# A change to a kernel

A Trainium2 kernel in Tile. Each change is traced through the code before it is run; then its result is given, and at the end why.

## The inputs

From the reference program:

~~~python
D_MODEL = 1024
BATCH = 1
SEQ = 256
DEPTH = 2
CONV_WIDTH = D_MODEL
CONV_TAPS = 3
RWKV_HEAD_DIM = 64
RWKV_WIDTH = D_MODEL
RWKV_HEADS = RWKV_WIDTH // RWKV_HEAD_DIM
RWKV_DECAY_LORA = max(32, int(round(1.8 * D_MODEL ** 0.5 / 32)) * 32)
RWKV_AAA_LORA = max(32, int(round(1.8 * D_MODEL ** 0.5 / 32)) * 32)
RWKV_MV_LORA = max(32, int(round(1.3 * D_MODEL ** 0.5 / 32)) * 32)
RWKV_GATE_LORA = max(32, int(round(0.6 * D_MODEL ** 0.8 / 32)) * 32)
RWKV_GN_EPS = 1e-5 * RWKV_HEAD_DIM
RWKV_COLS = 3 * RWKV_WIDTH + RWKV_DECAY_LORA + RWKV_AAA_LORA + RWKV_GATE_LORA
DILATED_GROUPS = ((128, 1), (512, 4), (2048, 16))
N_DIL_GROUPS = len(DILATED_GROUPS)
ATTN_HEADS_PER_GROUP = 8
ATTN_HEAD_DIM = 64
ATTN_WIDTH = N_DIL_GROUPS * ATTN_HEADS_PER_GROUP * ATTN_HEAD_DIM
ATTN_OUT_WIDTH = ATTN_HEADS_PER_GROUP * ATTN_HEAD_DIM
ATTN_BLOCK = 128
ROT_DIM = ATTN_HEAD_DIM // 4
ROPE_THETA = 500000.0
N_EXPERTS = 16
N_EXPERT_GROUPS = 4
TOP_K = 2
LN_EPS = 1e-5
~~~

The reference program's inputs, by name, type and shape:

~~~text
x: float32 [1, 256, 1024]
positions: int32 [1, 256]
ln_in_g: float32 [1024]
ln_in_b: float32 [1024]
w_in: float32 [2, 1024, 14112]
conv_w: float32 [2, 3, 1024]
rwkv_mu: float32 [2, 3360]
rwkv_w0: float32 [2, 1024]
rwkv_w2: float32 [2, 64, 1024]
rwkv_a0: float32 [2, 1024]
rwkv_a2: float32 [2, 64, 1024]
rwkv_g2: float32 [2, 160, 1024]
rwkv_v0: float32 [1, 1024]
rwkv_v1: float32 [1, 1024, 32]
rwkv_v2: float32 [1, 32, 1024]
rwkv_k_k: float32 [2, 1024]
rwkv_k_a: float32 [2, 1024]
rwkv_r_k: float32 [2, 16, 64]
rwkv_lnx_g: float32 [2, 1024]
rwkv_lnx_b: float32 [2, 1024]
p_a: float32 [2, 1024, 1024]
p_b: float32 [2, 1024, 1024]
p_c: float32 [2, 512, 1024]
w_o: float32 [2, 1024, 1024]
ln1_g: float32 [2, 1024]
ln1_b: float32 [2, 1024]
w_router: float32 [1024, 16]
router_bias: float32 [16]
w_gate: float32 [2, 16, 1024, 512]
w_up: float32 [2, 16, 1024, 512]
w_down: float32 [2, 16, 512, 1024]
ln2_g: float32 [2, 1024]
ln2_b: float32 [2, 1024]
~~~

## The kernel

This version passes the check below. Parts that the changes do not touch are left out, as marked.

~~~python
import math
import numpy as np
import concourse.bass as bass
import concourse.tile as tile
from concourse import mybir
F32 = mybir.dt.float32
F32R = mybir.dt.float32r
I32 = mybir.dt.int32
AF = mybir.ActivationFunctionType
ALU = mybir.AluOpType
AX = mybir.AxisListType
PSUM = bass.MemoryType.PSUM
D = 1024
S = 256
DEPTH = 2
KC = D // 128
NE = 16
CAP = 64
ALPHA = (2 * DEPTH) ** 0.25
LN_EPS = 1e-5
GN_EPS = 1e-5 * 64
C_DECAY = math.exp(-0.5)
GROUPS = ((128, 1), (512, 4), (2048, 16))
NEG = -1e30
FAR = 10000.0
O_GATE, O_CONV, O_RWKV, O_ATTN = 0, 3072, 6144, 9504
def _cm(v):
    return np.ascontiguousarray(v.reshape(-1, 128).T)
def _constants():
# ... lines 30 to 44 left out
    t = np.arange(64)
    out["blk"] = (p[:, None] // 64 == p[None] // 64).astype(np.float64)
    out["tri"] = (p[:, None] < p[None]).astype(np.float64)
    out["ones"] = np.ones((128, 128))
    out["alpha"] = ALPHA * np.eye(128)
    am = []
    for window, d in GROUPS:
        i = (128 + p)[:, None]
        j = np.arange(256)[None]
        ok = (j <= i) & ((i - j) % d == 0) & (i - j <= window)
        am.append(np.where(ok, 0.0, NEG))
    out["amask"] = np.concatenate(am, axis=1)
    out["place"] = np.broadcast_to(t[None] - FAR, (128, 64))
    inv = np.float32(500000.0) ** (-np.arange(0, 16, 2, dtype=np.float32) / np.float32(16))
    out["invf"] = np.broadcast_to(inv.astype(np.float64), (128, 8))
    out["before"] = np.broadcast_to(np.where(np.tril(np.ones((4, 4)), -1), -1e-37, 0.0).reshape(1, 16), (128, 16))
    mixer = ("scanm", "zmask", "lev", "eye32", "blk", "amask")
    off, cols = {}, ([], [])
    for k, v in out.items():
        i = int(k in mixer)
        off[k] = (i, sum(c.shape[1] for c in cols[i]), v.shape[1])
        cols[i].append(v.astype(np.float32))
    return off, [np.ascontiguousarray(np.concatenate(c, axis=1)) for c in cols]
_PCOLS = [("mu_r", 8), ("mu_k", 8), ("mu_v", 8), ("mu_l", 3), ("k_a", 8), ("w0", 8), ("a0", 8), ("v0", 8), ("k_k", 8),
          ("r_k", 8), ("lnx_g", 8), ("lnx_b", 8), ("conv", 24), ("lx_g", 8), ("lx_b", 8), ("l1_g", 8), ("l1_b", 8)]
_POFF = {}
# ... lines 71 to 74 left out
NPC = _n
NDV = _POFF["k_k"]
NPAR = 2 * NPC + KC * NE + NE
STAGES = [(name, j) for stages in ("wave 0", "conv 0123", "wave 1", "attn 0", "wave 2", "attn 1", "wave 3", "p_a 0123", "p_c 0123")
# ... lines 79 to 81 left out
    def wave(j):
        return [("w_in", O_RWKV + i * 1024 + 256 * j, 0) for i in range(3)]
    def attn(hh):
        return [("w_in", O_ATTN + i * 1536 + g * 512 + hh * 256, 1) for g in range(3) for i in range(3)]
    def under(name, j):
        i = 0 if name == "p_a" else 2
        return [("w_in", O_GATE + i * 1024 + 256 * j, 0), (name, 256 * j, 1 if name == "p_c" else 0)]
# ... lines 89 to 100 left out
def _layout(inp):
# ... lines 102 to 126 left out
    def tiles(w, c, rows):
        k = w.shape[0] // 128
        t = w[:, c:c + 256].reshape(k, 128, 256).transpose(1, 0, 2)
        if rows:
            return [t[:, o:o + 4].reshape(128, 1024) for o in range(0, k, 4)]
        return [t[:, :, o:o + 128].reshape(128, 1024) for o in (0, 128)]
    wm, wl = [], []
    for l in range(DEPTH):
        w = f["w_in"][l]
        src = {n: f[n][l] for n in ("w_in", "p_a", "p_b", "p_c", "w_o")}
        wm.append(np.stack([t for n, c, rows in _order() for t in tiles(src[n], c, rows)]))
        lora = np.concatenate([w[:, O_RWKV + 3072:O_RWKV + 3360], f["rwkv_v1"][max(l - 1, 0)]], axis=1)
        wl.append(np.concatenate([lora[:, a:b].reshape(KC, 128, b - a).transpose(1, 0, 2).reshape(128, KC * (b - a))
                                  for a, b in ((0, 128), (128, 208), (208, 320))], axis=1))
    arr["wm"] = np.stack(wm)
    arr["wl"] = np.stack(wl)
    lo = np.zeros((DEPTH, 4, 128, 4, 256), np.float32)
    for l in range(DEPTH):
        for j in range(4):
            c = slice(256 * j, 256 * j + 256)
            lo[l, j, :64, 0] = f["rwkv_w2"][l][:, c]
            lo[l, j, 64:, 0] = f["rwkv_a2"][l][:, c]
# ... lines 149 to 153 left out
    for n in ("w_gate", "w_up"):
        w = f[n].reshape(DEPTH, NE, 4, 2, 128, 512).transpose(0, 1, 2, 4, 3, 5)
        we.append(w.reshape(DEPTH, NE, 4, 128, 1024))
    w = f["w_down"].reshape(DEPTH, NE, 2, 2, 128, 2, 512).transpose(0, 1, 5, 2, 4, 3, 6)
    we.append(w.reshape(DEPTH, NE, 4, 128, 1024))
    arr["we"] = np.concatenate(we, axis=2)
    arr["norms"] = np.stack([f["ln_in_g"], f["ln_in_b"]] + [f[n][l] for l in range(DEPTH)
# ... lines 161 to 163 left out
    return {k: np.ascontiguousarray(v) for k, v in arr.items()}
N4, N2, NG, NP, NZ, NSM, NSS, AHEAD, AHEAD_E, SPLIT, NM, NT = 30, 18, 10, 2, 1, 16, 2, 5, 34, 2, 14, 17
LAG = (1, 3)
class Net:
    def __init__(self, tc, ap, out, dbg=None):
        self.tc, self.nc, self.ap, self.out, self.dbg = tc, tc.nc, ap, out, dbg
        self.n = 0
    def _t(self, tag, bufs, shape, dt, name, pool=None):
        self.n += 1
        return (pool or self.sb).tile(list(shape), dt, tag=tag, bufs=bufs, name=f"{name}_{self.n}")
    def pair(self, shape, name, dt=F32):
        return [self.t4(shape, name, dt) for _ in range(2)]
    def t4(self, shape, name, dt=F32):
        return self._t("t4", N4, shape, dt, name)
    def t2(self, shape, name, dt=F32):
        return self._t("t2", N2, shape, dt, name, self.wk)
    def tg(self, shape, name, dt=F32):
        return self._t("tg", NG, shape, dt, name)
    def tp(self, shape, name):
        return self._t("tp", NP, shape, F32, name, self.wk)
    def tz(self, shape, name):
        return self._t("tz", NZ, shape, F32, name, self.wk)
    def sm(self, shape, name, dt=F32):
        return self._t("sm", NSM, shape, dt, name)
    def bank(self, name):
        self.n += 1
        return self.ps.tile([128, 512], F32, tag="b", bufs=8, name=f"{name}_{self.n}")
    def show(self, name, ap):
        if self.dbg is not None and name in self.dbg:
            for i in range(2):
                self.nc.sync.dma_start(self.dbg[name][:, i, :], ap[i])
    def c(self, name):
        i, o, w = self.coff[name]
        if i:
            return self.cstm[:, o:o + w]
        return self.cst[:, o - 128:o - 128 + w] if o else self.ident
    def pcol(self, t, l, name, j=0, w=1):
        o = l * (NDV if t is self.dv else NPC) + _POFF[name] + j
        return t[:, o:o + w]
    def rsqrt(self, v, name, tag="sm"):
        nc = self.nc
        n = v.shape[1]
        y = self._t(tag, 4 if tag == "nr" else NSM, [128, n], F32, name + "y")
        t = self.sm([128, n], name + "t")
        nc.vector.tensor_scalar(y.bitcast(I32), v.bitcast(I32), -0.5, 1597463007.0, op0=ALU.mult, op1=ALU.add)
        for _ in range(3):
            nc.vector.tensor_tensor(t, y, y, op=ALU.mult)
            nc.vector.scalar_tensor_tensor(t, t, -0.5, v, op0=ALU.mult, op1=ALU.mult)
            nc.vector.scalar_tensor_tensor(y, t, 1.5, y, op0=ALU.add, op1=ALU.mult)
        return y
    def norm_params(self, i):
        g = self.t4([128, D], "ng")
        b = self.t4([128, D], "nb")
        n = self.ap["norms"]
        self.nc.sync.dma_start(g, n[2 * i:2 * i + 1, :].to_broadcast([128, D]))
        self.nc.sync.dma_start(b, n[2 * i + 1:2 * i + 2, :].to_broadcast([128, D]))
        return g, b
    def norm_scale(self, st):
        nc = self.nc
        mv = self.sm([128, 2, 2], "mv")
        for i in range(2):
            nc.vector.bn_aggr(mv[:, i, :], st[:, i, :, :])
        v = self.sm([128, 2], "v")
        nc.vector.tensor_scalar(v, mv[:, :, 1], LN_EPS, None, op0=ALU.add)
        r = self.rsqrt(v, "ln", "nr")
        nm = self._t("nr", 4, [128, 2], F32, "nm")
        nc.vector.scalar_tensor_tensor(nm, mv[:, :, 0], -1.0, r, op0=ALU.mult, op1=ALU.mult)
        return r, nm
    def to_cm(self, src):
        for pr in range(KC // 2):
            ps = self.bank("tr")
            for cc in range(2):
                for i in range(2):
                    self.nc.tensor.transpose(ps[:, cc * 256 + i * 128:cc * 256 + i * 128 + 128],
                                             src[i][:, (2 * pr + cc) * 128:(2 * pr + cc) * 128 + 128], self.c("ident"))
            yield pr, ps.rearrange("p (c t) -> p c t", c=2)
    def hilo(self, hi, lo, src, eng=None):
        self.nc.scalar.copy(hi, src)
        (eng or self.nc.vector).tensor_tensor(lo, src, hi.bitcast(F32), op=ALU.subtract)
    def load(self, i):
        s, _, parts = self.plan[i]
        if self.mo is not None and not parts and len(self.inmo) < NM and (self.ahead < AHEAD_E or len(self.inmo) * NT <= self.int4 * NM):
            t = self._t("mo", NM, [128, s.shape[1]], F32, "mo", self.mo)
            self.inmo.add(i)
        else:
            t = self.t4([128, s.shape[1]], "raw")
            self.int4 += 1
        self.nc.sync.dma_start(t, s)
        self.loaded[i] = t
    def load_ahead(self, i, n):
        for j in range(i, min(n + self.ahead, len(self.plan))):
            if j not in self.loaded and (j < n + AHEAD or not self.plan[j][2]):
                self.load(j)
# ... lines 257 to 271 left out
    def next_raw(self):
        self.asked += 1
        return self.raw(self.asked - 1)
    def open_pool(self, name):
        p = self.tc.tile_pool(name=name, bufs=1)
        return p, p.__enter__()
    def split_ahead(self, eng=None):
        i = self.asked
        while i < len(self.plan) and not self.plan[i][2]:
            i += 1
        while len(self.pre) <= SPLIT and i + len(self.pre) < len(self.plan) and self.plan[i + len(self.pre)][2]:
            w = self.raw(i + len(self.pre))
            hi = self.t4(w.shape, "wh", F32R)
            lo = self.t4(w.shape, "wl", F32R)
            self.hilo(hi, lo, w, eng)
            self.pre.append((hi, lo))
    def next_parts(self):
        self.split_ahead()
        self.asked += 1
        return self.pre.pop(0)
    def mm3(self, out, lh, ll, rh, rl, first, last):
        nc = self.nc
        nc.tensor.matmul(out, lh, rh, start=first, stop=False)
        nc.tensor.matmul(out, lh, rl, start=False, stop=False)
        nc.tensor.matmul(out, ll, rh, start=False, stop=last)
    def dense_w(self, x, tiles=((0, 128), (0, 128))):
        xh, xl = x
# ... lines 299 to 312 left out
    def dense_t(self, x):
        xh, xl = x
        ps = [self.bank("dt") for _ in range(2)]
        for hf in range(2):
            wh, wl = self.next_parts()
            for i in range(2):
                t = slice(128 * i, 128 * i + 128)
                for kk in range(4):
                    self.mm3(ps[i][:, 0:256], xh[hf][:, kk, t], xl[hf][:, kk, t], wh[:, kk, :], wl[:, kk, :],
                             hf + kk == 0, hf + kk == 4)
                self.pump()
        return ps
    def pump(self):
        for g in list(self.chains):
            try:
                next(g)
            except StopIteration:
                self.chains.remove(g)
    def drain_attention(self):
        while any(g.__name__ == "attention" for g in self.chains):
            self.pump()
    def drain(self):
        while self.chains:
            self.pump()
    def shift(self, ps, l, mu, j, dst, m=128, nch=2):
        nc = self.nc
        for c in range(nch):
            z = ps[:m, c * 256:c * 256 + 256]
            d = dst[:m, c, :]
            nc.scalar.activation(d, z, AF.Identity, scale=self.pcol(self.dv, l, mu, j + c)[:m])
            nc.vector.scalar_tensor_tensor(d[:, 1:], z[:, 0:255], self.pcol(self.par, l, mu, j + c)[:m], d[:, 1:],
                                           op0=ALU.mult, op1=ALU.add)
    def sig(self, t):
        self.nc.vector.tensor_scalar(t, t, 0.5, 0.5, op0=ALU.mult, op1=ALU.add)
    def wave(self, l, w, r, k, v, lo, lA, lG, lV, vf, yb):
# ... lines 348 to 351 left out
        for j in range(2):
            nc.tensor.matmul(ps[:, j * 256:j * 256 + 256], lo[0:64, 0, j * 128:j * 128 + 128], lA[0:64, :], start=True, stop=True)
        pa = self.bank("pa")
        for j in range(2):
            nc.tensor.matmul(pa[:, j * 256:j * 256 + 256], lo[64:128, 0, j * 128:j * 128 + 128], lA[64:128, :], start=True, stop=True)
        yield
        sg = self.t2([128, 2, 256], "sg")
# ... lines 359 to 368 left out
        P = self.tp([128, 8, 65], "P")
        nc.gpsimd.memset(P[:, :, 0:1], 1.0)
        nc.scalar.activation(P[:, :, 1:65], cum, AF.Exp, scale=-C_DECAY)
        nc.scalar.activation(cum, cum, AF.Exp, scale=C_DECAY)
        iP = cum
        self.sig(av)
        yield
        if l:
            pv = self.bank("pv")
            for j in range(2):
                nc.tensor.matmul(pv[:, j * 256:j * 256 + 256], lo[0:32, 3, j * 128:j * 128 + 128], lV, start=True, stop=True)
            sv = self.t2([128, 2, 256], "sv")
            for j in range(2):
                nc.scalar.activation(sv[:, j, :], pv[:, j * 256:j * 256 + 256], AF.Tanh, bias=self.pcol(self.dv, l, "v0", j0 + j), scale=0.5)
            self.sig(sv)
            dv = self.t2([128, 2, 256], "dv")
            nc.sync.dma_start(dv, vf[:, j0:j0 + 2, :])
            nc.vector.tensor_tensor(dv, dv, v, op=ALU.subtract)
            nc.vector.tensor_tensor(dv, dv, sv, op=ALU.mult)
            nc.vector.tensor_tensor(v, v, dv, op=ALU.add)
            yield
        sq = self.t2([128, 2, 256], "sq")
        kk = self.t2([128, 2, 256], "kk")
        for j in range(2):
            nc.vector.tensor_scalar(kk[:, j, :], k[:, j, :], self.pcol(par, l, "k_k", j0 + j), None, op0=ALU.mult)
        nc.scalar.activation(sq, kk, AF.Square)
        f = self.t2([128, 2, 256], "f")
        for j in range(2):
            nc.vector.tensor_scalar(f[:, j, :], av[:, j, :], self.pcol(par, l, "k_a", j0 + j), self.pcol(self.dv, l, "k_a", j0 + j),
                                    op0=ALU.mult, op1=ALU.add)
        nc.vector.tensor_tensor(k, k, f, op=ALU.mult)
        yield
        ar = self.t4([128, 2, 4, 128], "ar")
        bk = self.t4([128, 2, 4, 128], "bk")
        arv = ar.rearrange("p j (c2 par) (sl t) -> p (j c2) (par sl) t", par=2, sl=2)
        bkv = bk.rearrange("p j (c2 par) (sl t) -> p (j c2) (par sl) t", par=2, sl=2)
        Pv = P.rearrange("p (jc par) t -> p jc par t", par=2)
        iPv = iP.rearrange("p (jc par) t -> p jc par t", par=2)
        def ch(t):
            return t.rearrange("p j (c2 par t) -> p (j c2) par t", par=2, t=64)
        nc.vector.tensor_tensor(bkv[:, :, 0:4:3, :], ch(k), iPv, op=ALU.mult)
        nc.vector.scalar_tensor_tensor(arv[:, :, 1:3, :], ch(kk), -1.0, Pv[:, :, :, 0:64], op0=ALU.mult, op1=ALU.mult)
        nc.vector.tensor_tensor(kk, kk, av, op=ALU.mult)
        nc.vector.tensor_tensor(bkv[:, :, 1:3, :], ch(kk), iPv, op=ALU.mult)
        yield
        nc.vector.tensor_tensor(arv[:, :, 0:4:3, :], ch(r), Pv[:, :, :, 1:65], op=ALU.mult)
        PC = self.sm([128, 2, 4], "PC")
        nc.vector.tensor_copy(PC.rearrange("p j c -> p (j c)"), P[:, :, 64])
        nb = self.bank("nb")
        for j in range(2):
            for c in range(4):
                c2, p = divmod(c, 2)
                o = (j * 2 + c2) * 2
                nc.tensor.matmul(nb[64 - 64 * p:128 - 64 * p, o:o + 2], sq[:, j, 64 * c:64 * c + 64], self.c("blk")[:, 0:128:64], start=True, stop=True)
        n2 = self.sm([128, 2, 2, 2], "n2")
        nc.vector.tensor_scalar(n2, nb[:, 0:8].rearrange("p (j c q) -> p q j c", j=2, c=2), 1e-24, None, op0=ALU.max)
        nc.vector.reciprocal(n2, n2)
        tv = self.bank("tv")
        for c2 in range(2):
            for j in range(2):
                nc.tensor.transpose(tv[:, (c2 * 2 + j) * 128:(c2 * 2 + j) * 128 + 128], v[:, j, c2 * 128:c2 * 128 + 128], self.c("ident"))
        yield
        UV = [self.t2([128, 2, 2, 2, 64], f"UV{p}") for p in range(2)]
        for p in range(2):
            h = slice(64 * p, 64 * p + 64)
            nc.scalar.copy(UV[p][h].rearrange("p a b c d -> p (a b c d)"), tv[h, :])
        for j in range(2):
            nc.vector.scalar_tensor_tensor(f[:, j, :], r[:, j, :], self.pcol(par, l, "r_k", j0 + j), k[:, j, :],
                                           op0=ALU.mult, op1=ALU.mult)
        rk = f
        for _ in range(LAG[0]):
            yield
        Z = self.tz([128, 2, 2, 4, 128], "Z")
        zm = self.c("zmask").unsqueeze(1).to_broadcast([128, 2, 256])
        for q in range(2):
            hq = slice(64 * q, 64 * q + 64)
            for j in range(2):
                zb = self.bank("zb")
                for c in range(4):
                    nc.tensor.matmul(zb[:, c * 128:c * 128 + 128], bk[hq, j, c, :], ar[hq, j, c, :], start=True, stop=True)
                nc.vector.tensor_tensor(Z[:, q, j, :, :].rearrange("p (c2 par) t -> p c2 (par t)", par=2),
                                        zb.rearrange("p (c2 t) -> p c2 t", c2=2), zm, op=ALU.mult)
                yield
        XE = self.t2([128, 2, 8, 32], "XE")
        X, E = XE[:, 0], XE[:, 1]
        Zx = Z.rearrange("p q j (c2 par) t -> p (q j c2) (par t)", par=2)
        def strict(u, a, b):
            o = (1 - u) * 128 + u * 64
            return Zx[64 * u + a:64 * u + a + 32, :, o + b:o + b + 32]
        TF = self.t2([128, 8, 64], "TF")
        nv = n2.rearrange("p q j c -> p (q j c)")
        def scaled(d, u, a, b):
            h = slice(64 * u + a, 64 * u + a + 32)
            nc.vector.tensor_tensor(d[h], strict(u, a, b), nv[h].unsqueeze(2).to_broadcast([32, 8, 32]), op=ALU.mult)
        for u in range(2):
            for a in (0, 32):
                scaled(X, u, a, a)
        yield
        bkT = self.t4([128, 2, 4, 128], "bkT")
        for j in range(2):
            tb = self.bank("tb")
            for c in range(4):
                nc.tensor.transpose(tb[:, c * 128:c * 128 + 128], bk[:, j, c, :], self.c("ident"))
            nc.scalar.copy(bkT[:, j, :, :].rearrange("p c t -> p (c t)"), tb)
        AV = []
        for p in range(2):
            h = slice(64 * p, 64 * p + 64)
            pb = self.bank("pb")
            for q in range(2):
                for j in range(2):
                    for c2 in range(2):
                        o = ((q * 2 + j) * 2 + c2) * 64
                        nc.tensor.matmul(pb[:, o:o + 64], Z[h, q, j, 2 * c2 + p, :], UV[p][h, c2, j, q, :], start=True, stop=True)
            t = self.t2([128, 2, 2, 2, 64], f"AV{p}")
            nc.scalar.copy(t.rearrange("p a b c d -> p (a b c d)"), pb)
            AV.append(t)
        yield
        TT = self.t2([128, 2, 8, 32], "TT")
        T, Tt = TT[:, 0], TT[:, 1]
        WW = self.t2([128, 2, 8, 32], "W")
        lev = self.c("lev")
        def bc(a):
            return a.unsqueeze(1).to_broadcast([128, 8, 32])
        def flat(a):
            return a.rearrange("p i t -> p (i t)")
        def prod(lhs, rhs, name):
            b = self.bank(name)
            for i in range(8):
                for h in range(4):
                    hs = slice(32 * h, 32 * h + 32)
                    nc.tensor.matmul(b[hs, i * 32:i * 32 + 32], lhs[hs, i, :], rhs[hs, i, :], start=True, stop=True, tile_position=(32 * h, 32 * h))
            return b[:, 0:256].rearrange("p (i t) -> p i t", t=32)
        for u in range(2):
            nc.gpsimd.memset(TF[64 * u + 32:64 * u + 64, :, 0:32], 0.0)
            scaled(TF[:, :, 32:64], u, 0, 32)
        nc.vector.tensor_tensor(Tt, X, bc(lev[:, 0:32]), op=ALU.mult)
        nc.vector.tensor_tensor(Tt, Tt, bc(self.c("eye32")), op=ALU.add)
        nc.vector.transpose(flat(T), flat(Tt))
        yield
        for lv in range(1, 5):
            W = WW[:, lv % 2]
            nc.vector.tensor_tensor(E, X, bc(lev[:, 32 * lv:32 * lv + 32]), op=ALU.mult)
            b = prod(E, T, "mw")
            yield
            nc.scalar.copy(W, b)
            yield
            b = prod(Tt, W, "m")
            yield
            nc.vector.tensor_tensor(T, T, b, op=ALU.add)
            if lv < 4:
                nc.vector.transpose(flat(Tt), flat(T))
            yield
        nc.vector.transpose(flat(Tt), flat(T))
        b = self.bank("mw")
        bv = b[:, 0:256].rearrange("p (i t) -> p i t", t=32)
        for i in range(8):
            for u in range(2):
                h, g = slice(64 * u, 64 * u + 32), slice(64 * u + 32, 64 * u + 64)
                nc.tensor.matmul(bv[g, i, :], TF[h, i, 32:64], T[h, i, :], start=True, stop=True, tile_position=(64 * u, 64 * u + 32))
        yield
        W = WW[:, 1]
        for u in range(2):
            h, g = slice(64 * u, 64 * u + 32), slice(64 * u + 32, 64 * u + 64)
            nc.scalar.copy(W[g], bv[g])
            nc.vector.tensor_copy(TF[h, :, 0:32], Tt[h])
            nc.vector.tensor_copy(TF[g, :, 32:64], Tt[g])
        yield
        b = self.bank("mt")
        bv = b[:, 0:256].rearrange("p (i t) -> p i t", t=32)
        for i in range(8):
            for u in range(2):
                h, g = slice(64 * u, 64 * u + 32), slice(64 * u + 32, 64 * u + 64)
                nc.tensor.matmul(bv[h, i, :], W[g, i, :], Tt[g, i, :], start=True, stop=True, tile_position=(64 * u + 32, 64 * u))
        yield
        for u in range(2):
            h = slice(64 * u, 64 * u + 32)
            nc.vector.tensor_copy(TF[h, :, 32:64], bv[h])
        yield
        Ttv = TF.rearrange("p (q j c2) t -> p q j c2 t", q=2, j=2)
        y = self.t2([128, 2, 2, 2, 64], "y")
        St = None
        for c in range(4):
            c2, p = divmod(c, 2)
            u = 1 - p
            us, vs = slice(64 * u, 64 * u + 64), slice(64 * p, 64 * p + 64)
            GY = AV[p][:, :, :, c2, :]
            if c:
                for q in range(2):
                    hq = slice(64 * q, 64 * q + 64)
                    gb = self.bank("gb")
                    for j in range(2):
                        nc.tensor.matmul(gb[:, j * 64:j * 64 + 64], ar[hq, j, c, :], St[hq, j, :], start=True, stop=True)
                    nc.vector.tensor_tensor(GY[:, q, :, :], gb[:, 0:128].rearrange("p (j t) -> p j t", j=2), GY[:, q, :, :], op=ALU.add)
                yield
            ub = self.bank("ub")
            for j in range(2):
                for q in range(2):
                    o = (j * 2 + q) * 64
                    nc.tensor.matmul(ub[us, o:o + 64], Ttv[us, q, j, c2, :], GY[us, q, j, :], start=True, stop=True)
            nc.vector.tensor_tensor(UV[p][us, c2], ub[us, 0:256].rearrange("p (j q t) -> p j q t", j=2, q=2),
                                    n2[us, :, :, c2].rearrange("p q j -> p j q").unsqueeze(3).to_broadcast([64, 2, 2, 64]), op=ALU.mult)
            yield
            if c < 3:
                sb = self.bank("sb")
                for j in range(2):
                    for q in range(2):
                        nc.tensor.matmul(sb[64 * q:64 * q + 64, j * 64:j * 64 + 64], bkT[:, j, c, 64 * q:64 * q + 64],
                                         UV[p][:, c2, j, q, :], start=True, stop=True)
            yb_ = self.bank("yb")
            for q in range(2):
                for j in range(2):
                    o = (q * 2 + j) * 64
                    nc.tensor.matmul(yb_[vs, o:o + 64], Z[us, q, j, c, 64 * p:64 * p + 64], UV[p][us, c2, j, q, :], start=True, stop=True)
            if c < 3:
                sbv = sb[:, 0:128].rearrange("p (j t) -> p j t", j=2)
                dec = PC[:, :, c].unsqueeze(2).to_broadcast([128, 2, 64])
                Sn = self._t("ss", NSS, [128, 2, 64], F32, "S", self.wk)
                if St is None:
                    nc.vector.tensor_tensor(Sn, sbv, dec, op=ALU.mult)
                else:
                    nc.vector.tensor_tensor(Sn, sbv, St, op=ALU.add)
                    nc.vector.tensor_tensor(Sn, Sn, dec, op=ALU.mult)
                St = Sn
            nc.vector.tensor_tensor(y[vs, c2].rearrange("p j q t -> p q j t"), yb_[vs, 0:256].rearrange("p (q j t) -> p q j t", q=2, j=2),
                                    GY[vs], op=ALU.add)
            yield
        y8 = y.rearrange("p a b c t -> p (a b c) t")
        sm = self.sm([128, 8], "gs")
        nc.vector.tensor_reduce(sm, y8, axis=AX.X, op=ALU.add)
        nc.vector.tensor_scalar(sm, sm, -1.0 / 64, None, op0=ALU.mult)
        nc.vector.tensor_tensor(y8, y8, sm.unsqueeze(2).to_broadcast([128, 8, 64]), op=ALU.add)
        y2 = self.t2([128, 8, 64], "y2")
        nc.scalar.activation(y2, y8, AF.Square)
        yield
        va = self.sm([128, 8], "va")
        nc.vector.tensor_reduce(va, y2, axis=AX.X, op=ALU.add)
        nc.vector.tensor_scalar(va, va, 1.0 / 64, GN_EPS, op0=ALU.mult, op1=ALU.add)
        rs = self.rsqrt(va, "gn")
        nc.vector.tensor_tensor(y8, y8, rs.unsqueeze(2).to_broadcast([128, 8, 64]), op=ALU.mult)
        for _ in range(LAG[1]):
            yield
        bb = self.bank("bb")
        nc.tensor.matmul(bb, self.c("blk"), rk.rearrange("p j t -> p (j t)"), start=True, stop=True)
        yt = self.bank("yt")
        for j in range(2):
            for c2 in range(2):
                nc.tensor.transpose(yt[:, j * 256 + c2 * 128:j * 256 + c2 * 128 + 128], y[:, c2, j, :, :].rearrange("p q t -> p (q t)"),
                                    self.c("ident"))
        gb = self.bank("gg")
        for j in range(2):
            for i in range(2):
                nc.tensor.matmul(gb[:, j * 256:j * 256 + 256], lo[0:80, 1 + i, j * 128:j * 128 + 128], lG[:, i, :], start=(i == 0), stop=(i == 1))
        yield
        yc = self.t2([128, 2, 256], "yc")
        for j in range(2):
            nc.scalar.activation(yc[:, j, :], yt[:, j * 256:j * 256 + 256], AF.Identity,
                                 bias=self.pcol(par, l, "lnx_b", j0 + j), scale=self.pcol(par, l, "lnx_g", j0 + j))
        bo = y2.rearrange("p a t -> p (a t)").rearrange("p (j t) -> p j t", j=2)
        nc.vector.tensor_tensor(bo, bb.rearrange("p (j t) -> p j t", j=2), v, op=ALU.mult)
        yield
        nc.vector.tensor_tensor(yc, yc, bo, op=ALU.add)
        nc.vector.tensor_tensor(yb[w // 2][:, j0 % 4:j0 % 4 + 2, :], gb.rearrange("p (j t) -> p j t", j=2), yc, op=ALU.mult)
        yield
    def router_tables(self):
        nc = self.nc
        self.gw, self.gsum = [], []
        for l in range(DEPTH):
            gw = self.const.tile([128, KC, NE], F32, name=f"gw{l}")
            bw = self.tg([128, KC, NE], "bw")
            for t, n in ((gw, "l1_g"), (bw, "l1_b")):
                nc.vector.scalar_tensor_tensor(t, self.rw.rearrange("p (k e) -> p k e", e=NE), -1.0,
                                               self.pcol(self.par, l, n, 0, 8).unsqueeze(2).to_broadcast([128, KC, NE]),
                                               op0=ALU.mult, op1=ALU.mult)
            ks = self.sm([128, 2, NE], "ks")
            for i, t in enumerate((gw, bw)):
                nc.vector.tensor_reduce(ks[:, i, :], t.rearrange("p k e -> p e k"), axis=AX.X, op=ALU.add)
            b = self.bank("gs")
            nc.tensor.matmul(b[:, 0:2 * NE], self.c("ones"), ks.rearrange("p i e -> p (i e)"), start=True, stop=True)
            gsum = self.const.tile([128, 2, NE], F32, name=f"gsum{l}")
            nc.vector.tensor_copy(gsum, b[:, 0:2 * NE].rearrange("p (i e) -> p i e", i=2))
            self.gw.append(gw)
            self.gsum.append(gsum)
    def rope_tables(self):
        nc = self.nc
        pf = self.sm([128, 2], "pf")
        nc.vector.tensor_copy(pf, self.pos)
        a = self.sm([128, 2, 8], "ang")
        nc.vector.tensor_tensor(a, self.c("invf").unsqueeze(1).to_broadcast([128, 2, 8]), pf.unsqueeze(2).to_broadcast([128, 2, 8]), op=ALU.mult)
        m = self.sm([128, 2, 8], "m")
        nc.vector.tensor_scalar(m, a, 1.0 / (2 * math.pi), 12582912.0, op0=ALU.mult, op1=ALU.add)
        nc.vector.tensor_scalar(m, m, -12582912.0, None, op0=ALU.add)
        c1 = 6.28125
        c2 = float(np.float32(np.round((2 * math.pi - c1) * 2 ** 20) / 2 ** 20))
        c3 = float(np.float32(2 * math.pi - c1 - c2))
        for cc in (c1, c2, c3):
            nc.vector.scalar_tensor_tensor(a, m, -cc, a, op0=ALU.mult, op1=ALU.add)
        nc.vector.tensor_scalar(a, a, 3.1415925, -3.1415925, op0=ALU.min, op1=ALU.max)
        self.sin = self.const.tile([128, 2, 8], F32, name="sin")
        self.nsin = self.const.tile([128, 2, 8], F32, name="nsin")
        self.cos = self.const.tile([128, 2, 16], F32, name="cos")
# ... lines 669 to 674 left out
    def attention(self, hh, g, q, k, v, st, yc):
        nc = self.nc
        T = []
        for t, name in ((q, "qT"), (k, "kT")):
            tv = t.rearrange("p i (h e) -> p i h e", e=64)
            tmp = self.t2([128, 2, 4, 16], "rt")
            nc.vector.tensor_tensor(tmp[:, :, :, 0:8], tv[:, :, :, 8:16], self.nsin.unsqueeze(2).to_broadcast([128, 2, 4, 8]), op=ALU.mult)
            nc.vector.tensor_tensor(tmp[:, :, :, 8:16], tv[:, :, :, 0:8], self.sin.unsqueeze(2).to_broadcast([128, 2, 4, 8]), op=ALU.mult)
            nc.vector.tensor_tensor(tv[:, :, :, 0:16], tv[:, :, :, 0:16], self.cos.unsqueeze(2).to_broadcast([128, 2, 4, 16]), op=ALU.mult)
            nc.vector.tensor_tensor(tv[:, :, :, 0:16], tv[:, :, :, 0:16], tmp, op=ALU.add)
            yield
# ... lines 686 to 689 left out
            x = self.t2([128, 2, 256], name)
            nc.scalar.copy(x.rearrange("p a b -> p (a b)"), b)
            T.append(x)
            yield
        qT, kT = T
# ... lines 695 to 698 left out
        for qb in range(2):
            nk = 128 * (qb + 1)
            s = (s0, s1)[qb]
            for e in range(2):
                he = slice(64 * e, 64 * e + 64)
                b = self.bank("sc")
                for hp in range(2):
                    nc.tensor.matmul(b[:, hp * nk:hp * nk + nk], qT[he, hp, qb * 128:qb * 128 + 128], kT[he, hp, 0:nk], start=True, stop=True)
                o = g * 256 + 128 - qb * 128
                nc.vector.tensor_tensor(s[:, e, :, :], b[:, 0:2 * nk].rearrange("p (h t) -> p h t", h=2),
                                        am[:, o:o + nk].unsqueeze(1).to_broadcast([128, 2, nk]), op=ALU.add)
            yield
            nc.vector.tensor_reduce(mx[:, qb].rearrange("p hp e -> p e hp"), s, axis=AX.X, op=ALU.max)
# ... lines 712 to 723 left out
        for qb in range(2):
            s = (s0, s1)[qb]
            for kb in range(qb + 1):
# ... lines 727 to 734 left out
                else:
                    nc.scalar.copy(t.rearrange("p a b -> p (a b)"), b)
                pts.append(t)
                yield
        o = self.bank("o")
# ... lines 740 to 746 left out
        def bc(a):
            return a.unsqueeze(2).to_broadcast([128, 8, 64])
        if g == 0:
            acc = self.t2([128, 8, 64], "acc")
            nc.vector.tensor_copy(acc, ov)
            st.append((acc, den, nm))
        else:
            acc, den0, nm0 = st[-1]
# ... lines 755 to 769 left out
            nc.vector.tensor_tensor(acc, acc, tmp, op=ALU.add)
            st.append((acc, dn, nmn))
        yield
        if g == 2:
# ... lines 774 to 788 left out
    def mixer(self, l, h, vf):
        nc = self.nc
        self.ahead = AHEAD
        wk, self.wk = self.open_pool(f"wk{l}")
        self.cstm = self._t("tm", 1, self.ap["cstm"].shape, F32, "cstm", self.wk)
        src, (r, nm) = h
        h = self.pair([128, D], "h")
        for hf in range(2):
            o = slice(512 * hf, 512 * hf + 512)
            nc.scalar.activation(h[0][:, o], src[0][hf], AF.Identity, bias=nm[:, 0:1], scale=r[:, 0:1])
            nc.vector.tensor_scalar(h[1][:, o], src[1][hf], r[:, 1:2], nm[:, 1:2], op0=ALU.mult, op1=ALU.add)
        self.split_ahead(nc.gpsimd)
        x = (self.pair([128, 4, S], "xh", F32R), self.pair([128, 4, S], "xl", F32R))
        for pr, ps in self.to_cm(h):
            o = slice(2 * pr % 4, 2 * pr % 4 + 2)
            t = self.t2([128, 2, 256], "xc")
            for c in range(2):
# ... lines 806 to 822 left out
        if l:
            lV = self.t2([32, 256], "lV")
            nc.scalar.copy(lV, ps[0:32, 256:512])
        lA = lA[:, 0, :]
        nc.sync.dma_start(self.cstm, self.ap["cstm"])
# ... lines 828 to 836 left out
        def wave(w):
# ... lines 838 to 840 left out
            for i, mu in enumerate(("mu_r", "mu_k", "mu_v")):
# ... lines 842 to 844 left out
                if i == 2 and l == 0:
                    nc.sync.dma_start(vf[:, 2 * w:2 * w + 2, :], d)
                rkv.append(d)
            if self.serial:
                self.drain()
            self.chains.append(self.wave(l, w, *rkv, lo, lA, lG, lV, vf, yb))
        def attn(hh, yc):
            st = []
            for g in range(3):
                qkv = []
                for i in range(3):
                    ps = self.dense_t(x)
                    t = self.t2([128, 2, 256], "qkv"[i])
                    for ii in range(2):
                        nc.scalar.copy(t[:, ii, :], ps[ii][:, 0:256])
                    qkv.append(t)
                if self.serial:
                    self.drain()
                self.chains.append(self.attention(hh, g, *qkv, st, yc))
        def two(ps):
            return ps.rearrange("p (c t) -> p c t", c=2)
        def gate():
            ps = self.dense_w(x)
            t = self.tg([128, 2, 256], "gate")
            nc.scalar.activation(t, two(ps), AF.Tanh, scale=0.5)
            return t
        def under(t, ps, m):
            nc.vector.scalar_tensor_tensor(t, t, 1.0, two(ps), op0=ALU.add, op1=ALU.mult)
            if m is not None:
                nc.vector.tensor_tensor(t, m, t, op=ALU.add)
            return t
# ... lines 876 to 878 left out
        def conv(j):
            ps = self.dense_w(x)
            tc_ = self.t2([128, 2, 256], "tc")
            nc.scalar.copy(tc_, two(ps))
            ps = self.dense_w(x)
            t = self.tp([128, 2, 258], "tcv")
            nc.gpsimd.memset(t[:, :, 0:2], 0.0)
            nc.vector.tensor_tensor(t[:, :, 2:258], two(ps), tc_, op=ALU.mult)
            a = self.t2([128, 2, 256], "cv")
# ... lines 888 to 894 left out
            nc.vector.tensor_tensor(a, two(ps), a, op=ALU.mult)
            o = slice(2 * j % 4, 2 * j % 4 + 2)
            self.hilo(ya[0][j // 2][:, o, :], ya[1][j // 2][:, o, :], a)
        for what, j in STAGES:
# ... lines 899 to 906 left out
            else:
# ... lines 908 to 910 left out
                m[j] = under(t, self.dense_w(ya) if what == "p_a" else self.dense_w(yc, ((0, 128), (128, 128))), m[j])
        gb = [gate() for _ in range(4)]
        self.drain()
        ybs = (self.pair([128, 4, S], "ybh", F32R), self.pair([128, 4, S], "ybl", F32R))
        for i in range(2):
            self.hilo(ybs[0][i], ybs[1][i], yb[i])
        wk.__exit__(None, None, None)
        mo, self.mo = self.open_pool(f"mo{l}")
        self.mo_pool = mo
        mm = (self.pair([128, 4, S], "mh", F32R), self.pair([128, 4, S], "ml", F32R))
        for j in range(4):
            o = slice(2 * j % 4, 2 * j % 4 + 2)
            mh, ml = mm[0][j // 2][:, o, :], mm[1][j // 2][:, o, :]
            t = under(gb[j], self.dense_w(ybs), m[j])
            nc.scalar.activation(mh, t, AF.Copy, scale=0.5)
            nc.vector.scalar_tensor_tensor(ml, t, 0.5, mh.bitcast(F32), op0=ALU.mult, op1=ALU.subtract)
# ... lines 927 to 932 left out
        def block(j, ps):
            o = slice(256 * j, 256 * j + 256)
            for i in range(2):
                nc.vector.tensor_tensor(h[i][:, o], h[i][:, o], ps[i][:, 0:256], op=ALU.add)
# ... lines 937 to 943 left out
            hc = self.tg([128, 2, 256], "hc")
            nc.scalar.copy(hc.rearrange("p a b -> p (a b)"), b)
            yield
            for cc in range(2):
# ... lines 948 to 950 left out
        for j in range(4):
            self.chains.append(block(j, self.dense_t(mm)))
        self.drain()
        r, nm = self.norm_scale(st)
# ... lines 955 to 959 left out
    def moe(self, l, u, r, nm, lg):
        nc = self.nc
        self.ahead = AHEAD_E
        gb = [[self.tg([128, 512], "n") for _ in range(2)] for _ in range(2)]
        for hf in range(2):
            for j in range(2):
                n = 2 * (1 + 2 * l) + j
                nc.sync.dma_start(gb[hf][j], self.ap["norms"][n:n + 1, 512 * hf:512 * hf + 512].to_broadcast([128, 512]))
        us = (self.pair([128, D], "uh", F32R), self.pair([128, D], "ul", F32R))
        nc.scalar.activation(u[0], u[0], AF.Identity, bias=nm[:, 0:1], scale=r[:, 0:1])
        nc.gpsimd.tensor_scalar(u[1], u[1], r[:, 1:2], nm[:, 1:2], op0=ALU.mult, op1=ALU.add)
        self.load_ahead(self.asked, self.asked)
        def s16(n):
            return self.sm([128, 2, NE], n)
        def s2(n):
            return self.sm([128, 2], n)
        def b16(a):
            return a.unsqueeze(2).to_broadcast([128, 2, NE])
        V = nc.vector
        mx = s2("mx")
        V.tensor_reduce(mx, lg, axis=AX.X, op=ALU.min)
        sm = s2("sm")
# ... lines 982 to 984 left out
        for i in range(2):
            nc.scalar.copy(us[0][i], u[i])
        sel = s16("sel")
        for i in range(2):
            V.scalar_tensor_tensor(sel[:, i, :], self.rbias, sm[:, i:i + 1], ex[:, i, :], op0=ALU.mult, op1=ALU.add)
        def before(a, n, name):
            d = self._t("sq", 2, [128, n, 4, 4], F32, name)
            V.tensor_tensor(d, a.unsqueeze(2).to_broadcast([128, n, 4, 4]), a.unsqueeze(3).to_broadcast([128, n, 4, 4]), op=ALU.subtract)
            d16 = d.rearrange("p n a b -> p n (a b)")
            V.tensor_tensor(d16, d16, self.c("before").unsqueeze(1).to_broadcast([128, n, 16]), op=ALU.is_gt)
            c = self.sm([128, n, 4], name)
            V.tensor_reduce(c, d, axis=AX.X, op=ALU.add)
            return c
# ... lines 998 to 1002 left out
        V.tensor_reduce(gs.rearrange("p i g -> p (i g)"), t, axis=AX.X, op=ALU.add)
        cg = before(gs, 2, "cg").rearrange("p i g -> p (i g)").unsqueeze(2).to_broadcast([128, 8, 4])
        mask = s16("mask")
        mv = mask.rearrange("p i (g e) -> p (i g) e", e=4)
# ... lines 1007 to 1009 left out
        m32 = mask.rearrange("p i e -> p (i e)")
        nc.tensor.matmul(rb[:, 0:2 * NE], self.c("tri"), m32, start=True, stop=False)
        nc.tensor.matmul(rb[:, NE:2 * NE], self.c("ones"), mask[:, 0, :], start=False, stop=True)
        rr = s16("rr")
        V.scalar_tensor_tensor(rr, mask, -FAR, rb[:, 0:2 * NE].rearrange("p (i e) -> p i e", i=2), op0=ALU.mult, op1=ALU.add)
        io = self.c("place").unsqueeze(1).to_broadcast([128, 4, 64])
        def places(g):
            o = self.tg([128, 2, 4, 64], "O", F32R)
            e = slice(4 * g, 4 * g + 4)
            for i in range(2):
                V.tensor_tensor(o[:, i], io, rr[:, i, e].unsqueeze(2).to_broadcast([128, 4, 64]), op=ALU.is_equal)
            return o
        nxt = places(0)
        for i in range(2):
            nc.gpsimd.tensor_tensor(us[1][i], u[i], us[0][i].bitcast(F32), op=ALU.subtract)
        comb = s16("comb")
        V.tensor_tensor(comb, ex, mask, op=ALU.mult)
        V.tensor_reduce(sm, comb, axis=AX.X, op=ALU.add)
        V.reciprocal(sm, sm)
        V.tensor_scalar(sm, sm, 0.5, None, op0=ALU.mult)
        V.tensor_tensor(comb, comb, b16(sm), op=ALU.mult)
# ... lines 1031 to 1048 left out
        for p in range(NE // 2):
            if p % 2 == 0:
                O = nxt
# ... lines 1052 to 1128 left out
        def stats():
            for i in range(2):
                for hf in range(2):
                    V.bn_stats(st[:, i, hf, :], acc[i][hf])
# ... lines 1133 to 1139 left out
        return acc, self.norm_scale(st)
    def rest(self, l, u, over, us, uc, bufs, half):
        nc = self.nc
        us = [[t.bitcast(F32) for t in part] for part in us]
# ... lines 1144 to 1154 left out
            def part(w, k):
                t = bufs[self.turn]
                self.turn = 1 - self.turn
                nc.sync.dma_start(t, self.ap["we"][l, bass.ds(e, 1), w].rearrange("a p n -> p (a n)"))
                return t.rearrange("p (k n) -> p k n", k=k)
# ... lines 1160 to 1184 left out
    def build(self, serial=False, layers=DEPTH):
# ... lines 1186 to 1188 left out
        with tc.tile_pool(name="const", bufs=1) as self.const, tc.tile_pool(name="sb", bufs=1) as self.sb, \
                tc.tile_pool(name="ps", bufs=1, space=PSUM) as self.ps:
# ... lines 1191 to 1194 left out
            self.ident = self.const.tile([128, 128], F32, name="ident")
            nc.sync.dma_start(self.ident, ap["cst"][:, 0:128])
            self.par = self.const.tile([128, NPAR], F32, name="par")
            nc.sync.dma_start(self.par, ap["par"])
            self.pos = self.const.tile([128, 2], I32, name="pos")
            nc.sync.dma_start(self.pos, ap["pos"])
            self.cst = self.const.tile([128, cst[0].shape[1] - 128], F32, name="cst")
# ... lines 1202 to 1218 left out
            self.dv = self.const.tile([128, DEPTH * NDV], F32, name="dv")
# ... lines 1220 to 1232 left out
            self.hsave = nc.dram_tensor("hsave", (DEPTH, 2, 128, D), F32).ap()
            self.ovd = nc.dram_tensor("ovd", (NE, 128, 2), F32).ap()
            vf = nc.dram_tensor("vfirst", (128, KC, S), F32).ap()
# ... lines 1236 to 1249 left out
_IN = ["x", "pos", "cst", "cstm", "par", "wm", "wl", "lo", "we", "norms"]
def kernel(**inputs):
    import concourse.bacc as bacc
    from concourse.bass_utils import run_bass_kernel_spmd
    arr = _layout(inputs)
    nc = bacc.Bacc("TRN2", target_bir_lowering=False, num_devices=1)
    aps = {n: nc.dram_tensor(f"in_{n}", arr[n].shape, mybir.dt.from_np(arr[n].dtype), kind="ExternalInput").ap() for n in _IN}
    out = nc.dram_tensor("out_h", (S, D), F32, kind="ExternalOutput").ap()
    with tile.TileContext(nc) as tc:
        Net(tc, aps, out).build()
    r = run_bass_kernel_spmd(nc, [{f"in_{n}": arr[n] for n in _IN}], core_ids=[0])
    return r.results[0]["out_h"].reshape(1, S, D)
~~~

## The check

Each version is built for the chip and then run in the instruction-level simulator with its race detector on. The run must end, and the outputs must be finite and agree with the reference within bounds. A version can fail by a data race, a semaphore race, a deadlock, NaN or inf, wrong values, a read of memory that it has not written, or a refusal by the build. The simulator fills memory that was never written with NaN and refuses most reads of bytes that still belong to an earlier tile. Tile gives a tile its slot at its first write; tiles of one tag take their slots in the order in which the code first writes them, while other ready work may be reordered; a deadlock over slots is found when the kernel is built. The race detector takes semaphore waits and drains, with what follows from them, as order. Queue order serves between TensorE's matmuls and transposes, except in the row-tile case below; on another engine it does not order a compute instruction's write after an earlier compute instruction's read, whatever the distance. It also counts as data races, when nothing orders them, two engines on one PSUM bank and 32-partition quadrant, reads included; two matmuls from different row tiles of one tiling mode into one bank and quadrant; and two Pool instructions in which different Q7 cores both read or both write the same 16 partitions, the cores being counted from each operand's start partition. A wait on an engine's compute instruction covers its earlier compute instructions. Most reads of SBUF or PSUM bytes last written under another tensor's name are refused, padding included.

## Change 1, to the kernel above

~~~diff
--- before.py
+++ after.py
@@ -470,18 +470,6 @@
             for c in range(4):
                 nc.tensor.transpose(tb[:, c * 128:c * 128 + 128], bk[:, j, c, :], self.c("ident"))
             nc.scalar.copy(bkT[:, j, :, :].rearrange("p c t -> p (c t)"), tb)
-        AV = []
-        for p in range(2):
-            h = slice(64 * p, 64 * p + 64)
-            pb = self.bank("pb")
-            for q in range(2):
-                for j in range(2):
-                    for c2 in range(2):
-                        o = ((q * 2 + j) * 2 + c2) * 64
-                        nc.tensor.matmul(pb[:, o:o + 64], Z[h, q, j, 2 * c2 + p, :], UV[p][h, c2, j, q, :], start=True, stop=True)
-            t = self.t2([128, 2, 2, 2, 64], f"AV{p}")
-            nc.scalar.copy(t.rearrange("p a b c d -> p (a b c d)"), pb)
-            AV.append(t)
         yield
         TT = self.t2([128, 2, 8, 32], "TT")
         T, Tt = TT[:, 0], TT[:, 1]
@@ -551,20 +539,21 @@
             c2, p = divmod(c, 2)
             u = 1 - p
             us, vs = slice(64 * u, 64 * u + 64), slice(64 * p, 64 * p + 64)
-            GY = AV[p][:, :, :, c2, :]
-            if c:
+            gb = self.bank("gb")
+            for j in range(2):
                 for q in range(2):
-                    hq = slice(64 * q, 64 * q + 64)
-                    gb = self.bank("gb")
-                    for j in range(2):
-                        nc.tensor.matmul(gb[:, j * 64:j * 64 + 64], ar[hq, j, c, :], St[hq, j, :], start=True, stop=True)
-                    nc.vector.tensor_tensor(GY[:, q, :, :], gb[:, 0:128].rearrange("p (j t) -> p j t", j=2), GY[:, q, :, :], op=ALU.add)
-                yield
+                    o = slice((j * 2 + q) * 64, (j * 2 + q) * 64 + 64)
+                    nc.tensor.matmul(gb[us, o], Z[vs, q, j, c, us], UV[p][vs, c2, j, q, :], start=True, stop=(c == 0))
+                    if c:
+                        nc.tensor.matmul(gb[us, o], ar[64 * q:64 * q + 64, j, c, us], St[64 * q:64 * q + 64, j, :], start=False, stop=True)
+            G = self.t2([128, 2, 2, 64], "G")
+            nc.vector.tensor_copy(G[us].rearrange("p j q t -> p (j q t)"), gb[us, 0:256])
+            yield
             ub = self.bank("ub")
             for j in range(2):
                 for q in range(2):
                     o = (j * 2 + q) * 64
-                    nc.tensor.matmul(ub[us, o:o + 64], Ttv[us, q, j, c2, :], GY[us, q, j, :], start=True, stop=True)
+                    nc.tensor.matmul(ub[us, o:o + 64], Ttv[us, q, j, c2, :], G[us, j, q, :], start=True, stop=True)
             nc.vector.tensor_tensor(UV[p][us, c2], ub[us, 0:256].rearrange("p (j q t) -> p j q t", j=2, q=2),
                                     n2[us, :, :, c2].rearrange("p q j -> p j q").unsqueeze(3).to_broadcast([64, 2, 2, 64]), op=ALU.mult)
             yield
@@ -575,10 +564,12 @@
                         nc.tensor.matmul(sb[64 * q:64 * q + 64, j * 64:j * 64 + 64], bkT[:, j, c, 64 * q:64 * q + 64],
                                          UV[p][:, c2, j, q, :], start=True, stop=True)
             yb_ = self.bank("yb")
-            for q in range(2):
-                for j in range(2):
-                    o = (q * 2 + j) * 64
-                    nc.tensor.matmul(yb_[vs, o:o + 64], Z[us, q, j, c, 64 * p:64 * p + 64], UV[p][us, c2, j, q, :], start=True, stop=True)
+            for j in range(2):
+                for q in range(2):
+                    o = slice((j * 2 + q) * 64, (j * 2 + q) * 64 + 64)
+                    if c:
+                        nc.tensor.matmul(yb_[vs, o], ar[64 * q:64 * q + 64, j, c, vs], St[64 * q:64 * q + 64, j, :], start=True, stop=False)
+                    nc.tensor.matmul(yb_[vs, o], Z[:, q, j, c, vs], UV[p][:, c2, j, q, :], start=(c == 0), stop=True)
             if c < 3:
                 sbv = sb[:, 0:128].rearrange("p (j t) -> p j t", j=2)
                 dec = PC[:, :, c].unsqueeze(2).to_broadcast([128, 2, 64])
@@ -589,8 +580,7 @@
                     nc.vector.tensor_tensor(Sn, sbv, St, op=ALU.add)
                     nc.vector.tensor_tensor(Sn, Sn, dec, op=ALU.mult)
                 St = Sn
-            nc.vector.tensor_tensor(y[vs, c2].rearrange("p j q t -> p q j t"), yb_[vs, 0:256].rearrange("p (q j t) -> p q j t", q=2, j=2),
-                                    GY[vs], op=ALU.add)
+            nc.scalar.copy(y[vs, c2].rearrange("p j q t -> p (j q t)"), yb_[vs, 0:256])
             yield
         y8 = y.rearrange("p a b c t -> p (a b c) t")
         sm = self.sm([128, 8], "gs")
~~~

### Trace

1. The hunks, in order.
- Hunk 1 removes the `AV` block: two `pb` banks (tag `b`), 16 matmuls, two ScalarE copies, two `t2` tiles `AV0`, `AV1`.
- Hunk 2 replaces `GY` and the two per-`q` `gb` banks with one `gb` bank per chunk `c`. It is written at `gb[us, o]`, 64 columns per `(j, q)`, by a `Z`·`UV` matmul and, for `c > 0`, an `ar`·`St` matmul. A new `t2` tile `G` [128, 2, 2, 64] is filled on `us` by VectorE, and `ub` reads `G[us, j, q, :]`.
- Hunk 3 makes `yb_[vs, o]` a group of `ar`·`St` (for `c > 0`) plus `Z[:, q, j, c, vs]`·`UV[p][:, c2, j, q, :]`, in column order `(j, q)`.
- Hunk 4 replaces the VectorE add into `y[vs, c2]` with a ScalarE copy from `yb_[vs, 0:256]`.

2. Is the arithmetic preserved? The old `GY[us]` was `Z[vs, q, j, c, us]ᵀ·UV[vs]` plus `ar[hq, j, c, us]ᵀ·St[hq]`. The new `gb[us]` holds the same two terms. The old `y[vs]` was `Z[us, .., vs]ᵀ·UV[us]` plus `GY[vs]`, and `GY[vs]` was `Z[vs, .., vs]ᵀ·UV[vs]` plus `ar[hq, .., vs]ᵀ·St`. The new 128-row matmul sums both `Z` halves, and the `ar` term is added beside it. Column order `(j*2+q)*64` matches `"p j q t -> p (j q t)"` for both `G` and `y`. The `St` read by `yb_` is traced before `St = Sn`, so it is the same state that `gb` read. Taken as sequential code, the sums agree.

3. Who writes the newly read bytes? `UV[p][vs]` comes from `nc.scalar.copy(UV[p][h]..., tv[h, :])` for all `c2`. `UV[p][us, c2]` comes from the `tensor_tensor` after `ub` in the same trip, before `yb_` reads all 128 partitions. `Z` is written whole by the `zm` multiply. `G[us]` is written, and only `G[us]` is read. `St` is first read at `c = 1`, after `Sn` of `c = 0`. Every read has its writer under its own name.

4. Do the written-bits hold? In `gb` at `c = 1` the order is: start at columns 0:64, accumulate at 0:64, start at 64:128, accumulate at 64:128, and so on to 192:256. The Trainium skill, "PSUM — Partial Sum Buffer", states that a start matmul clears the bits of the bank and quadrants it writes, and leaves the data alone. Each group is closed before the next start, so finished columns keep their sums. `yb_` follows the same pattern. In issue order the accumulation is right.

5. Row tiles in `gb`. A matmul's row tile is the start partition of its operands. The `Z[vs]` matmul has K = 64 and M = 64, rows from `64p`. The `ar[64q:64q+64]` matmul also has K = 64 and M = 64, rows from `64q`. Both belong to the 64×64 tiling.
- `c = 0`: p = 0, vs = 0:64, us = 64:128. There are four matmuls, all from rows 0:64, with no `ar` term. One row tile only.
- `c = 1`: p = 1, vs = 64:128, us = 0:64. At j = 0, q = 0, the `Z` matmul uses rows 64:128 into `gb[0:64, 0:64]`. The next instruction, `ar[0:64, 0, 1, us]`·`St[0:64]`, uses rows 0:64 into the same `gb[0:64, 0:64]`. That is two row tiles on one bank, quadrants 0 and 1. At q = 1 both use rows 64:128, directly after the row-0 matmul.
- `c = 2`: p = 0, vs = 0:64, us = 64:128. At q = 0 both use rows 0:64; at q = 1 `ar` uses rows 64:128, into quadrants 2 and 3 of the same bank.
- `c = 3`: the pattern of `c = 1`.

6. Does anything order those pairs? Both are TensorE instructions on one PSUM tile, with no other engine's instruction on `gb` between them. The `ar` matmul may wait on VectorE for `St`, but `Sn` was written in trip `c = 0`, and that write does not depend on the `Z` matmul of trip `c = 1`. So the wait carries no order from it. The check accepts queue order between TensorE instructions except across row tiles, and counts this pair as a data race. The Trainium skill, "PSUM — Partial Sum Buffer", agrees: different row tiles cannot write one bank at once, software must synchronise them, and measured runs gave the collision error. The removed lines kept the tiles apart: `gb = self.bank("gb")` stood inside `for q`, so each `hq` had its own bank, and `pb = self.bank("pb")` stood inside `for p`. The first conflict falls at `c = 1`, j = 0, q = 0, in the first wave of layer 0, on every schedule.

7. Row tiles in `yb_`. At `c = 0` only 128-row matmuls are issued. At `c = 1`, `yb_[64:128]` gets `ar` rows 0:64 (q = 0), a 128-row matmul, `ar` rows 64:128 (q = 1), then another 128-row matmul. The two `ar` matmuls are different row tiles of the 64×64 mode in one bank, quadrants 2 and 3, with no semaphore between them. Whether the 128-row matmul between them, being of another tiling mode, passes order along, the Trainium skill does not say. This is a likely second race, later in the trip than step 6.

8. The new copies. The VectorE copy into `G[us]` reads `gb` after its last matmul, with Tile's wait, and is the only non-TensorE user of that bank. It has one PSUM input and the same start partition on both sides. The ScalarE copy is likewise the only reader of `yb_`; the VectorE ops beside it read `sb`, a different bank. It writes `y[vs, c2]`, 256 contiguous fp32 per partition, and the later `tensor_reduce` on `y8` gets a cross-engine wait. Both are legal fp32 operands.

9. Waits removed with the old blocks. The ScalarE copies out of `pb` held `UV[p]` readers ahead of the later `UV[p][us, c2]` write only indirectly; those halves are disjoint, and Tile tracks the new reads. The VectorE adds into `GY` separated the two `q` banks; their loss is part of step 6.

10. Slots. Tag `t2` loses `AV0` and `AV1`, which were live from before the inversion into the chunk loop, `AV0` to trip `c = 2` and `AV1` to its end. It gains four `G` tiles of 1 KiB per partition, each released after its `ub` matmuls. The peak falls within `N2 = 18`. Tag `b` takes one `gb` per trip for all four trips, against two for each of three trips plus two `pb`. Every bank's reader is traced before the following `yield`. The surrounding order in `dense_w` and the head of `wave` is left out and is not relied on.

11. Weighing. Values, first writes, written-bits and slot use all close. The certain fault is step 6: `Z[vs]` from rows 64:128 and `ar[0:64]` from rows 0:64 write `gb[0:64]` back to back at `c = 1`, ordered only by the queue. The `yb_` pair of step 7 ranks behind it. The build should accept the kernel, and the race detector should then report a PSUM bank conflict between row tiles.

Verdict before the run: it fails with a data race (chance of passing: 4 in 100).

### Result

The version failed with a data race.

~~~text
PsumBankConflict: PSUM bank conflict (core 0): PE WRITE(gb_212_1630) and the earlier PE WRITE(gb_212_1630) both use PSUM bank 5, partitions 0-31, and nothing orders them: the earlier instruction is PE instruction #1035 and engine PE is only synchronized with PE instructions through #1018. PSUM collision: two Tensor Engine matmuls from different row tiles (stationary operands at SBUF partitions 64 and 0, tiling mode 64x64) write the same PSUM bank quadrant (partitions 0-63 and 0-63) without ordering. The PE array runs different row tiles of one tiling mode concurrently; on trn2 this is NRT error 1004 (PSUM_COLLISION) at 4 or more fp32 columns per matmul and silently wrong sums at 1-2 columns.
Prior Instruction I-1631 :  PE Matmult out=[dt.float32@gb_212_1630_set:[[512, 64], [1, 64]]] in=[dt.float32@UV1_121_710_set+32768:[[512, 64], [1, 64]], dt.float32@Z_122_727_set+131200:[[2048, 64], [1, 64]]] start_tensor_calc=True stop_tensor_calc=False tile_size=(64, 64) tile_position=(64, 0) 
Current Instruction I-1632 :  PE Matmult wait:S[DVE_49]>=171 out=[dt.float32@gb_212_1630_set:[[512, 64], [1, 64]]] in=[dt.float32@S_211_1615_set:[[128, 64], [1, 64]], dt.float32@ar_111_653_set+128:[[1024, 64], [1, 64]]] start_tensor_calc=False stop_tensor_calc=True tile_size=(64, 64) tile_position=(0, 0) 
~~~

## Trying a fix

Step 6 found it: PE #1035 is the `ar`·`St` matmul at rows 0, after the `Z` matmul at rows 64, both into `gb_212`. Here each 64x64 row tile gets its own bank; step 7's two `ar` tiles in `yb_` are parted likewise.

~~~diff
--- before.py
+++ after.py
@@ -544,9 +544,14 @@
                 for q in range(2):
                     o = slice((j * 2 + q) * 64, (j * 2 + q) * 64 + 64)
-                    nc.tensor.matmul(gb[us, o], Z[vs, q, j, c, us], UV[p][vs, c2, j, q, :], start=True, stop=(c == 0))
-                    if c:
-                        nc.tensor.matmul(gb[us, o], ar[64 * q:64 * q + 64, j, c, us], St[64 * q:64 * q + 64, j, :], start=False, stop=True)
+                    nc.tensor.matmul(gb[us, o], Z[vs, q, j, c, us], UV[p][vs, c2, j, q, :], start=True, stop=(c == 0 or q == u))
+                    if c and q == p:
+                        nc.tensor.matmul(gb[us, o], ar[vs, j, c, us], St[vs, j, :], start=False, stop=True)
             G = self.t2([128, 2, 2, 64], "G")
             nc.vector.tensor_copy(G[us].rearrange("p j q t -> p (j q t)"), gb[us, 0:256])
+            if c:
+                ga = self.bank("ga")
+                for j in range(2):
+                    nc.tensor.matmul(ga[us, j * 64:j * 64 + 64], ar[us, j, c, us], St[us, j, :], start=True, stop=True)
+                nc.vector.tensor_tensor(G[us, :, u, :], ga[us, 0:128].rearrange("p (j t) -> p j t", j=2), G[us, :, u, :], op=ALU.add)
             yield
             ub = self.bank("ub")
@@ -564,11 +569,12 @@
                         nc.tensor.matmul(sb[64 * q:64 * q + 64, j * 64:j * 64 + 64], bkT[:, j, c, 64 * q:64 * q + 64],
                                          UV[p][:, c2, j, q, :], start=True, stop=True)
-            yb_ = self.bank("yb")
-            for j in range(2):
-                for q in range(2):
-                    o = slice((j * 2 + q) * 64, (j * 2 + q) * 64 + 64)
+            for q in range(2):
+                yb_ = self.bank("yb")
+                for j in range(2):
+                    o = slice(j * 64, j * 64 + 64)
                     if c:
                         nc.tensor.matmul(yb_[vs, o], ar[64 * q:64 * q + 64, j, c, vs], St[64 * q:64 * q + 64, j, :], start=True, stop=False)
                     nc.tensor.matmul(yb_[vs, o], Z[:, q, j, c, vs], UV[p][:, c2, j, q, :], start=(c == 0), stop=True)
+                nc.scalar.copy(y[vs, c2, :, q, :], yb_[vs, 0:128].rearrange("p (j t) -> p j t", j=2))
             if c < 3:
                 sbv = sb[:, 0:128].rearrange("p (j t) -> p j t", j=2)
@@ -581,5 +587,4 @@
                     nc.vector.tensor_tensor(Sn, Sn, dec, op=ALU.mult)
                 St = Sn
-            nc.scalar.copy(y[vs, c2].rearrange("p j q t -> p (j q t)"), yb_[vs, 0:256])
             yield
         y8 = y.rearrange("p a b c t -> p (a b c) t")
~~~

`gb` now takes only rows `vs`, `ga` only rows `us`, and each `yb_` bank one `ar` row tile. Reads precede the next bank of the pair, so slot pressure hardly grows. The remaining risk is `yb_`: 64-row and 128-row matmuls still share a bank, which the rule excuses because it speaks of one tiling mode. The sums regroup only one head's term, so values should hold. Chance of passing: 77 in 100.

The patched version passed the check.

The run confirms that `gb`, `ga` and the `yb_` banks, together, satisfy the check; the patched version was not run on a chip. No run tested the `yb_` split alone. The cause's "PE #1035 is the `ar`·`St` matmul" is false: the message gives that number to the earlier instruction, the `Z` matmul. The patch cures the fault, but gives up PSUM accumulation of head `u`'s `ar` term for `G`, which VectorE adds at `c > 0`; `yb_` still accumulates both heads.

## Why change 1 failed

The rule that decides the case comes from the check and the message, and the PSUM page cited in step 6 agrees: software must order different row tiles of one tiling mode on one bank and quadrant. Before the change, a fresh `self.bank("gb")` per `q` and `self.bank("pb")` per `p` kept the tiles apart.

A chip is exposed to the same fault: that page measured error 1004 from 4 fp32 columns, and these matmuls write 64 (not run on a chip).

The trace in hindsight. Steps 5 and 6 decided it, naming the reported pair; the message confirms that the VectorE wait carries no order. Two false steps. Step 9, "adds into `GY` separated the two `q` banks": the separate `self.bank("gb")` tiles did; the `q = 1` matmuls read nothing from the `q = 0` add. Step 10, "Every bank's reader is traced before the following `yield`": true in the chunk loop but not throughout `wave`; `prod(E, T, "mw")` is read after a `yield`. Step 10's peak within `N2 = 18` was uncounted and step 6's "first wave of layer 0" rested on left-out lines; the build accepting settles only that the slots suffice. Step 7's `yb_` race stays open: the `gb` conflict came first, and the patched version parts the two `ar` tiles before any run could report them. Its pass does show that 64-row and 128-row matmuls in one `yb_` bank are not reported.

To carry over. When a change merges matmuls from separate PSUM tiles into one bank, list each matmul's operand start partition and tile size for every loop trip. Two row tiles of one tiling mode on the same bank and quadrant need separate banks or quadrants, a common start partition, full-height operands, or a real wait or an explicit drain between them, since queue order does not serve.
